# A change to a kernel

A Trainium2 kernel in raw Bass. Each change is traced through the code before it is run; then its result is given, and at the end why.

## The inputs

From the reference program:

~~~python
D_MODEL = 1024
BATCH = 1
SEQ = 1024
DEPTH = 1
CTX_LEN = 256
GRID_W = 64
GLA_HEADS = 4
GLA_DK = 128
GLA_DV = 256
GLA_KW = GLA_HEADS * GLA_DK
GLA_VW = GLA_HEADS * GLA_DV
GATE_RANK = 16
GATE_NORM = 16.0
CHUNK = 64
ROPE_BASE = 10000.0
POOL_WINDOWS = (2, 4, 8, 16)
POOL_GROUPS = 4
POOL_W = D_MODEL
POOL_GW = POOL_W // POOL_GROUPS
EPS = 1e-6
IN_SPLITS = (GLA_KW, GLA_KW, GLA_VW, GLA_VW, GATE_RANK, GATE_RANK, POOL_W, POOL_W, D_MODEL, D_MODEL)
D_IN = 2 * GLA_KW + 2 * GLA_VW + 2 * GATE_RANK + 2 * POOL_W + 2 * D_MODEL
HEAD_DIM = 64
N_HEADS = D_MODEL // HEAD_DIM
N_FOX_HEADS = N_HEADS // 2
N_SB_HEADS = N_HEADS - N_FOX_HEADS
FOX_WIDTH = N_FOX_HEADS * HEAD_DIM
SB_WIDTH = N_SB_HEADS * HEAD_DIM
MIX_WIDTH = FOX_WIDTH + SB_WIDTH
IN_COLS = 3 * FOX_WIDTH + N_FOX_HEADS + 3 * SB_WIDTH
D_FF = ((8 * D_MODEL // 3 + 127) // 128) * 128
CONV_WIDTH = 3
BLOCK_Q = 128
_drawn_inputs = setup_inputs
def setup_inputs(seed=0):
    out = dict(first_inputs(seed))
    for name, value in second_inputs(seed + 1).items():
        if name != "x":
            out[name + "_2"] = value
    return out
def setup_inputs(seed=0):
    import zlib
    import numpy as np
    out = dict(_drawn_inputs(seed))
    spreads = {}
    factors = {'b_mod': 3.776, 'conv_b_2': 5.013}
    for name, (base, spread) in spreads.items():
        noise = np.random.default_rng([zlib.crc32(name.encode()), seed]).standard_normal(out[name].shape)
        drawn = base * np.exp(spread * noise) if base else spread * noise
        out[name] = __import__('jax').numpy.asarray(drawn.astype(out[name].dtype))
    for name, factor in factors.items():
        out[name] = (out[name] * factor).astype(out[name].dtype)
    return out
~~~

## The kernel

This version passes the check below. Parts that the changes do not touch are left out, as marked.

~~~python
import numpy as np
import concourse.bass as bass
from concourse import mybir
F32 = mybir.dt.float32
F32R = mybir.dt.float32r
BF16 = mybir.dt.bfloat16
U8 = mybir.dt.uint8
U16 = mybir.dt.uint16
ALU = mybir.AluOpType
ACT = mybir.ActivationFunctionType
AX = mybir.AxisListType
P = 128
D = 1024
KT = D // P
T = 1024
TT = T // P
TC = 256
NB = 512
EPS = 1e-6
HEADS, DK, DV = 4, 128, 256
# ... lines 21 to 37 left out
DFF = 2816
FT = DFF // P
# ... lines 40 to 67 left out
J_FFN = J_OUT2 + KT
# ... lines 69 to 76 left out
    def mark(self, engine, name, ins, turn=None):
        ins.then_inc(self.sems[engine], 1)
        self.n[engine] += 1
        key = (engine, name) if turn is None else (engine, name, turn)
        assert key not in self.at, key
        self.at[key] = (self.n[engine], self.loop.get(engine))
        return ins
    def value(self, engine, name, turn=None):
# ... lines 85 to 88 left out
        if (engine, name) not in table:
# ... lines 90 to 94 left out
        before, per = self.known.get(loop, (0, 1))
        return before + (n - before) + turn * per
    def wait(self, eng, engine, name, turn=None):
        if type(turn) is int and turn < 0:
            return
        eng.wait_ge(self.sems[engine], self.value(engine, name, turn))
    def wait_last(self, eng, engine, names, turn=None):
        self.wait(eng, engine, max(names, key=lambda name: self.value(engine, name, 0)), turn)
# ... lines 103 to 107 left out
        self.before = self.n[engine]
# ... lines 109 to 115 left out
def program(nc, a, out, known):
    base = (nc.sbuf_base + 511) // 512 * 512
    KB = 1024
    END = 229344 - base
    def sb(name, off, shape, dt=F32):
        return nc.alloc_sbuf_tensor_at(name, shape, dt, offset=base + off)[tuple(slice(None) for _ in shape)]
# ... lines 122 to 145 left out
    S2 = nc.alloc_psum_tensor("S2", [P, 2 * NB], F32)[:, :]
    U2 = nc.alloc_psum_tensor("U2", [P, 2 * NB], F32)[:, :]
# ... lines 148 to 157 left out
    S = Steps(known)
    S.start(nc, ("pe", "act", "dve", "pool"))
    engines = {"pe": nc.tensor, "act": nc.scalar, "dve": nc.vector, "pool": nc.gpsimd}
    def passes(slot, mov, tiles, dst, n_cols=T, late=None):
        return products((w_hi[:, slot], w_lo[:, slot]), mov, tiles, dst, n_cols, late)
    def products(weights, mov, tiles, dst, n_cols, late=None):
# ... lines 164 to 188 left out
        dst, src = w_hi[:, slot, 0:kt, :], w_raw[:, slot, 0:kt, :]
# ... lines 190 to 192 left out
    def split_lo(j, slot, kt=KT):
        nc.gpsimd.wait_ge(w_hi_made, j + 1 - J_GLA)
        nc.gpsimd.tensor_tensor(w_lo[:, slot, 0:kt, :], w_raw[:, slot, 0:kt, :],
                                w_hi[:, slot, 0:kt, :].bitcast(F32), ALU.subtract).then_inc(w_ready, 1)
# ... lines 197 to 237 left out
    rstd = take("x_rstd", [P, TT])
# ... lines 239 to 337 left out
    with nc.Block() as block:
        @block.sync
        def _(sp):
# ... lines 341 to 365 left out
            S.wait(sp, "pool", "gate weights cleared")
# ... lines 367 to 380 left out
        def _(g):
# ... lines 382 to 387 left out
            S.wait(g, "dve", ("ctx low", 1))
# ... lines 389 to 396 left out
        def _(pe):
# ... lines 398 to 433 left out
            S.wait(pe, "dve", ("ctx low", 0))
# ... lines 435 to 443 left out
            S.wait(pe, "dve", "x rstd diagonals")
# ... lines 445 to 447 left out
            S.wait(pe, "dve", ("ctx low", 1))
# ... lines 449 to 524 left out
        def _(act):
# ... lines 526 to 567 left out
            def evac(j):
# ... lines 569 to 571 left out
                if kind == "ctx":
                    src = src[:, 0:TC]
                    if n == 0:
                        src, dst = src[0:2 * RANK], lrc[0:2 * RANK]
                        S.wait(act, "pool", "ctx low rank cleared")
# ... lines 577 to 661 left out
        def _(v):
            def do(name, ins):
                S.mark("dve", name, ins)
                S.wait(v, "dve", name)
# ... lines 666 to 721 left out
            S.wait(v, "pe", "x rstd spread")
# ... lines 723 to 731 left out
            def decay_sums():
                S.wait(v, "pool", "chunk mask")
                for d in range(2):
                    S.wait(v, "act", ("ctx gate logs", d))
# ... lines 736 to 842 left out
        def _(sp):
# ... lines 844 to 851 left out
            S.wait(sp, "pool", "head gate weights cleared")
            def load_gates(h):
                S.wait(sp, "pool", "gate weights", h - 1)
# ... lines 855 to 870 left out
        def _(g):
# ... lines 872 to 876 left out
            def gate_weights(h):
# ... lines 878 to 880 left out
                S.wait(g, "pool", "gate weights' high part", h)
                S.mark("pool", "gate weights", g.tensor_tensor(wuph[2 * R:3 * R], wup_raw[2 * R:3 * R], wuph[2 * R:3 * R].bitcast(F32), ALU.subtract), h)
                S.wait(g, "pool", "gate weights", h)
# ... lines 884 to 892 left out
        def _(pe):
# ... lines 894 to 907 left out
            def gates(h, d):
                S.wait(pe, "pool", "gate weights", h)
                S.wait(pe, "act", "lr high")
                S.wait(pe, "dve", "lr low")
# ... lines 912 to 922 left out
            def last_job(n):
                j = gla_job(HEADS - 1, 9)
                if n == 0:
                    pe.wait_ge(w_ready, j + 1)
                    S.wait(pe, "act", "gate evac 1", HEADS - 1)
# ... lines 928 to 1016 left out
            S.wait(pe, "act", "gate evac 2", HEADS - 1)
# ... lines 1018 to 1027 left out
        def _(act):
# ... lines 1029 to 1089 left out
            def gate(h, i):
# ... lines 1091 to 1096 left out
                S.wait(act, "act", f"gate evac {i}", h)
# ... lines 1098 to 1108 left out
            for h in range(HEADS):
# ... lines 1110 to 1150 left out
                for i in range(4):
                    if not more:
                        for k in ((0, 1), (), (2, 3, 4, 5), (6, 7))[i]:
                            act.wait_ge(b_landed[k], 16)
                            S.mark("act", ("b hi", k), act.activation(H[0][:, k, :], H[1][:, k, :].bitcast(F32), ACT.Copy))
# ... lines 1156 to 1158 left out
                    elif more and i == 1:
# ... lines 1160 to 1171 left out
        def _(v):
            def me(name, h):
                S.wait(v, "dve", name, h)
# ... lines 1175 to 1184 left out
            def logs(h):
                for d in range(2):
                    S.wait(v, "act", f"gate logs {d}", h)
# ... lines 1188 to 1202 left out
            def stage(h, w, first, second):
                if w >= 2:
                    S.wait(v, "pe", f"level {w - 2}" if w > 2 else "keys turned 11", h)
                elif w == 0:
# ... lines 1207 to 1235 left out
            def o_scaled(h):
                S.wait(v, "act", "summed r1", h)
                S.mark("dve", "o rstd", v.reciprocal(o_sq[1], o_sq[1]), h)
                me("o rstd", h)
# ... lines 1240 to 1247 left out
            S.wait(v, "act", "lr of low weights")
            S.mark("dve", "lr sum", v.tensor_tensor(lr_sum, G[J_LR % 2][0:R, :], lr_low, ALU.add))
            S.wait(v, "act", "lr first high")
            S.mark("dve", "lr low", v.tensor_tensor(lr[R:2 * R, :], lr_sum, lr[0:R, :].bitcast(F32), ALU.subtract))
# ... lines 1252 to 1311 left out
        BANKS = [G[0], G[1], S2, U2]
# ... lines 1313 to 1325 left out
        def low_parts(j0, first, pairs, kt=KT):
            with nc.gpsimd.Fori(first, pairs) as i:
                for m in range(2):
                    split_lo(j0 + 2 * i + m, (j0 + m) % 2, kt)
# ... lines 1330 to 1355 left out
        def residual_dve(name, j0, fetched=None, gate=False, squares=True):
# ... lines 1357 to 1361 left out
            with v.Fori(0, KT // 2) as i:
                for m in range(2):
# ... lines 1364 to 1368 left out
                    by = mod[:, bass.ds(16 + k, 1), 0:1].rearrange("p a b -> p (a b)") if gate else 1.0
# ... lines 1370 to 1393 left out
        def _(pe):
            freed = {1: ("act", "gate evac 3", HEADS - 1), 2: ("dve", "placed 7", HEADS - 1), 3: ("act", "summed r1", HEADS - 1)}
# ... lines 1396 to 1403 left out
        def _(act):
            for k in range(KT):
# ... lines 1406 to 1409 left out
                S.mark("act", "a hi", act.activation(A[0][:, k, :], A[1][:, k, :].bitcast(F32), ACT.Copy), k)
            S.wait(act, "dve", "brb job", KT - 1)
            S.enter("act", "bra")
            with act.Fori(0, KT // 2) as i:
                for m in range(2):
# ... lines 1415 to 1418 left out
                    S.mark("act", f"mix hi {m}", act.activation(tile2(H[0], 2 * i + m), bs[:, m, :], ACT.Copy))
# ... lines 1420 to 1430 left out
        def _(v):
            def do(name, ins):
                S.mark("dve", name, ins)
                return name
            def me(name, turn=None):
                S.wait(v, "dve", name, turn)
# ... lines 1437 to 1456 left out
            v.memset(U2, 0.0)
            me(do("out zero", v.memset(S2, 0.0)))
            for k in range(KT):
# ... lines 1460 to 1466 left out
                S.mark("dve", "out scaled sum", v.tensor_tensor(bs[:, 1, :] if end else U2, U2, bs[:, 1, :], ALU.add), k)
# ... lines 1468 to 1484 left out
        assert o <= 64 * KB, o
        o = W0 + 64 * KB
        qt = take("projected", [P, T])
        SETS = [heads_set(0), odd]
        assert o <= W0 + 96 * KB, o
        o = W0 + 96 * KB
# ... lines 1491 to 1508 left out
        E = [G[1], U2]
# ... lines 1510 to 1533 left out
        for s in range(-SHIFT, STEPS):
            q, n = stream(s)
            if n == 1 and q <= ROUNDS:
                for half in range(2):
                    use_u(("v", 2 * (q - 1) + half), ("act", "v copied", 2 * (q - 1) + half))
            if s > TILES and s % TILES == 2:
                use_u(("o", 2 * (s // TILES) - 1), ("act", "outT", 2 * (s // TILES) - 1))
            for c, _, _ in GROUP_AT.get(s, ()):
                use_u(("p", c), ("act", "p copied", c))
# ... lines 1543 to 1560 left out
        tokens = (slice(0, NB), slice(NB, T))
        x3_d, act_d = scratch("x3_d", (KT, P, T)), scratch("act_d", (FT, P, T))
# ... lines 1563 to 1567 left out
        def read_of(k):
            return tokens[0] if k % 2 == 0 else slice(0, T)
        T_raw = sb("sums_raw", W0 + 32 * KB, [P, 4, PAIRS_OF, NB])
        T_hi, T_lo = sb("sums_hi", W0, [P, 4, PAIRS_OF, NB], F32R), sb("sums_lo", W0 + 32 * KB, [P, 4, PAIRS_OF, NB], F32R)
        TERM_AT = (3, 2, 0, 1)
        def hole(x, k):
            return (32 * x + 4 * k + 2) * KB
        SPAN = 2 * KB
        AREA = W0 + 64 * KB
        s0 = J_FFN % 2
        w_hi_at, w_lo_at = (72 + 4 * s0) * KB, (80 + 4 * s0) * KB
        w_hi_other, w_lo_other = (76 - 4 * s0) * KB, (84 - 4 * s0) * KB
        SLOT_AT = {"11": (hole(0, 0), hole(1, 0)), "S4": (hole(0, 2), hole(1, 2)), "12": (hole(0, 4), hole(1, 4)),
                   "S2": (w_hi_at, w_hi_at + SPAN), "S1": (w_lo_at, w_lo_at + SPAN),
                   "S3": (w_hi_other, w_hi_other + SPAN), "22": (w_lo_other, w_lo_other + SPAN)}
        slot_hi = {n: sb(f"up_hi_{n}", at[0], [P, PAIRS_OF, P], F32R) for n, at in SLOT_AT.items()}
# ... lines 1584 to 1590 stand in the diff
        silu_g = sb("silu_gate", AREA + 16 * KB, [P, T])
        made = sb("made", AREA + 24 * KB, [P, 2, T])
        UP_ORDER = ("11", "S4", "12", "S2", "S1", "S3", "22")
        def sums_high(i, js):
            S.mark("act", f"sums' high part {i} {js.start}", nc.scalar.activation(T_hi[:, TERM_AT[i], js], T_raw[:, TERM_AT[i], js], ACT.Copy))
        def sums_low(i, js):
            S.wait(nc.vector, "act", f"sums' high part {i} {js.start}")
            S.mark("dve", f"sums' low part {i} {js.start}", nc.vector.tensor_tensor(T_lo[:, TERM_AT[i], js], T_raw[:, TERM_AT[i], js], T_hi[:, TERM_AT[i], js].bitcast(F32), ALU.subtract))
        def raw_part(p, name):
            m, half = int(name[0]) - 1, int(name[1]) - 1
            return up_raw[p % 2][:, m, :, :].rearrange("p (j e) c -> p j e c", e=2)[:, :, half, :]
        def raw_loaded(eng, p):
            eng.wait_ge(raw_landed[p % 2], 32 * (p // 2) + 32)
        def slab_free(eng, p, name):
            if p:
                S.wait(eng, "pe", f"product {name}", p - 1)
            elif name in ("S2", "S1"):
                eng.wait_ge(gemm_done, J_FFN - 1)
            elif name in ("S3", "22"):
                eng.wait_ge(gemm_done, J_FFN)
        def slab_source(p, name):
            return summed[name] if name[0] == "S" else raw_part(p, name)
        def slab_high(eng, p, name):
            slab_free(eng, p, name)
            if name[0] == "S":
                S.wait(eng, "pool", f"made {name}", p)
            else:
                raw_loaded(eng, p)
            S.mark("act", f"high {name}", eng.activation(slot_hi[name], slab_source(p, name), ACT.Copy), p)
# ... lines 1620 to 1622 left out
        fox = sb("fox_heads", W0 + 32 * KB, [P, HEADS, T])
        OUT_ORDER = (0, 2, 4, 6, 1, 3, 5, 7)
        EARLY_PAIRS = [(G[1], G[0], U2)[k % 3] for k in range(KT)]
        LATE_PAIRS = [(U2, G[1], G[0])[i % 3] for i in range(KT - 2)] + [G[1], U2]
# ... lines 1627 to 1663 left out
        def _(g):
# ... lines 1665 to 1680 left out
            for s in range(-TILES - SHIFT, STEPS - TILES):
# ... lines 1682 to 1684 left out
                j = J_ATT + 3 * q + {1: 1, 7: 2, 12: 3}.get(n, KT * KT)
# ... lines 1686 to 1691 left out
                S.mark("pool", "heads hi", g.tensor_tensor(chunks(A[0][:, k, :]), chunks(A[1][:, k, :].bitcast(F32)), ones.unsqueeze(1).to_broadcast([P, TT, P]), ALU.mult), k)
                S.wait(g, "pool", "heads hi", k)
                S.mark("pool", "heads lo", g.tensor_tensor(A[1][:, k, :], A[1][:, k, :].bitcast(F32), A[0][:, k, :].bitcast(F32), ALU.subtract), k)
# ... lines 1695 to 1701 stand in the diff
                    heads_low(2 * m - 3)
        @block.tensor
        def _(pe):
# ... lines 1705 to 1729 left out
            def piece(q, p):
# ... lines 1731 to 1733 left out
                if part == 0:
# ... lines 1735 to 1738 left out
                    elif q or h > 3:
# ... lines 1740 to 1746 left out
                elif part == 2:
# ... lines 1748 to 1750 left out
            def scores(g):
# ... lines 1752 to 1754 left out
                if g < 2:
                    S.wait(pe, "act", ("rstd12 copied", "rstd1 copied")[g], 1)
# ... lines 1757 to 1760 left out
                if g % TILES == 0:
                    S.wait(pe, "act", "k high", r)
                    S.wait(pe, "dve", "k low", r)
# ... lines 1764 to 1779 left out
            def values(g):
# ... lines 1781 to 1785 left out
                elif g % 4 == 0:
                    S.wait(pe, "dve", "out", g // 4 - 1)
                if g % TILES == 0:
                    S.wait(pe, "act", "v copied", 2 * r + 1)
                for c, b0, n in GROUP_AT[g]:
                    S.wait(pe, "act", "p copied", c)
# ... lines 1792 to 1844 left out
            def early(k):
# ... lines 1846 to 1849 left out
                elif k == 1:
                    S.wait(pe, "dve", "out", STEPS // 4 - 1)
                elif k == 2:
# ... lines 1853 to 1882 left out
        def _(act):
# ... lines 1884 to 1887 left out
            def rstd_copied(name, dst, bank):
                S.wait(act, "pe", f"{name} spread")
                for n in range(2):
                    S.mark("act", f"{name} copied", act.activation(dst[:, n * NB:(n + 1) * NB], bank[:, n * NB:(n + 1) * NB], ACT.Copy), n)
            act.wait_ge(gemm_done, J_FL + 1)
            S.mark("act", "f of low weights", act.activation(OT[0:S_HEADS, :], G[0][FL_LOW, :], ACT.Copy))
# ... lines 1894 to 1904 left out
            def w_high(j):
                act.wait_ge(w_landed[j % 2], 16 * (j // 2 + 1 - J_GLA // 2))
                act.wait_ge(gemm_done, j - 1)
                S.mark("act", "w high", act.activation(w_hi[:, j % 2], w_raw[:, j % 2], ACT.Copy), j)
            def q_high(q, hh):
# ... lines 1910 to 1913 left out
                act.activation(Qh[hh][other_rows(hh), :], qt[own_rows(hh), :], ACT.Copy)
                S.mark("act", f"q high {hh}", act.activation(Qh[hh][own_rows(hh), :], qt[own_rows(hh), :], ACT.Copy), q)
            def k_high(q):
                Ks = SETS[q % 2][2]
                S.wait(act, "dve", "evac", 6 * q + 3)
                for hh in range(2):
                    ins = act.activation(Ks[hh][own_rows(hh), :], qt[own_rows(hh), :], ACT.Copy)
                S.mark("act", "k high", ins, q)
            def v_copied(r):
                v = SETS[r % 2][3]
                S.wait(act, "pe", "values", ROUND_GROUPS * (r - 1) - 1)
                for half in range(2):
                    S.wait(act, "pe", "v turned", 2 * r + half)
                    S.mark("act", "v copied", act.activation(v[:, 4 * half:4 * half + 4, :], blocks_of(bank_of_u(("v", 2 * r + half)), 4), ACT.Copy), 2 * r + half)
            def probs_copied(g):
                for c, _, n in GROUP_AT[g]:
                    S.wait(act, "pe", "turned", c)
                    S.wait(act, "pe", "values", c - 2)
                    S.mark("act", "p copied", act.activation(pT[c % 2][:, 0:n, :], blocks_of(bank_of_u(("p", c)), n), ACT.Copy), c)
# ... lines 1933 to 1959 left out
            def heads_high(k, src):
                S.mark("act", "heads hi", act.activation(A[0][:, k, :], src, ACT.Copy), k)
# ... lines 1962 to 2011 left out
            S.mark("act", "sb spread", act.activation(gs[:, 1, :], S2, ACT.Copy))
# ... lines 2013 to 2016 left out
            S.mark("act", "fox spread", act.activation(gs[:, 0, :], S2, ACT.Copy))
            def parts_high(m):
                split_hi(act, J_OUT2 + m, (J_OUT2 + m) % 2, (J_OUT2 + m) // 2 + 1)
            for m in range(2, HEADS):
                parts_high(m)
                for k in (2 * m - 4, 2 * m - 3):
                    S.wait(act, "dve", "fox normed", k)
                    S.mark("act", "fox hi", act.activation(A[0][:, k, :], fox[:, k, :], ACT.Copy), k)
# ... lines 2025 to 2031 left out
            parts_high(HEADS + 1)
            for i, k in enumerate(OUT_ORDER):
# ... lines 2034 to 2041 stand in the diff
                    sums_high(1, slice(0, 3))
                    S.wait(act, "dve", "out2 last 1")
                    high(k, tokens[1], "out2 last hi 1")
# ... lines 2045 to 2047 left out
                    high(k, tokens[0], "out2 last hi 0")
# ... lines 2049 to 2051 left out
                if i == 7:
                    S.wait(act, "pe", "product 11", 0)
                    S.mark("act", "first product", act.activation(first_product, G[1][:, 0:NB], ACT.Copy), 0)
                if i:
                    S.wait(act, "dve", "out2 sum", OUT_ORDER[i - 1])
                S.mark("act", "out2 square", act.activation(bs[:, 1, :], X2[:, k, :], ACT.Square), k)
                if i < 7:
# ... lines 2059 to 2067 stand in the diff
        def _(v):
            def do(name, ins, turn=None):
                S.mark("dve", name, ins, turn)
                return name
            def me(name, turn=None):
                S.wait(v, "dve", name, turn)
# ... lines 2074 to 2084 left out
            def diagonals(name, dst, rstd):
                do(f"{name} diagonals", v.tensor_tensor(dst.rearrange("p (t c) -> p t c", c=P), ident.unsqueeze(1).to_broadcast([P, TT, P]),
                                                        rstd.unsqueeze(2).to_broadcast([P, TT, P]), ALU.mult))
            diagonals("rstd12", bs[:, 0, :], ss[:, 1, :])
            diagonals("rstd1", bs[:, 1, :], ss[:, 0, :])
            S.wait(v, "act", "rstd12 copied", 1)
            v.wait_ge(gemm_done, J_FL + 1)
            g8, l8, F8 = ON.rearrange("p t d -> p (t d)")[0:S_HEADS, :], OT[0:S_HEADS, :], fwork[0:S_HEADS, :]
            S.wait(v, "act", "f of low weights")
# ... lines 2094 to 2102 left out
            def evac(q, h):
# ... lines 2104 to 2106 left out
                elif m == 1:
                    S.wait(v, "act", "q high 1", q)
                    me("q low", q)
                else:
                    S.wait(v, "act", "k high", q)
                    me("k low", q)
# ... lines 2113 to 2119 left out
            def q_low(q):
# ... lines 2121 to 2126 left out
                do("q low", ins, q)
            def k_low(q):
# ... lines 2129 to 2132 left out
                do("k low", ins, q)
            def chain(g):
# ... lines 2135 to 2137 left out
                if x == "f":
# ... lines 2139 to 2141 left out
                    elif tt == 0:
# ... lines 2143 to 2145 left out
                    do("first", v.tensor_tensor_reduce(out=p, in0=(masked_sums if mask_in_sums(g) else fsum[hh])[:, 0:w], in1=Z[g % 2][:, 0:w], scale=1.0, scalar=1e30,
                                                       op0=ALU.add, op1=ALU.min, accum_out=mn[:, g % 2, :]), g)
# ... lines 2148 to 2152 left out
                    do("first", v.tensor_tensor_scan(left[:, T - w:T][:, ::-1], n_[:, 0:w][:, ::-1], n_[:, 0:w], 1.0, ALU.mult, ALU.bypass), g)
# ... lines 2154 to 2175 left out
            for s in range(-TILES - SHIFT, STEPS + 1):
# ... lines 2177 to 2202 left out
                if s == STEPS - 1:
                    S.wait(v, "act", "sb root")
                    do("sb rstd", v.reciprocal(ss[:, 0, :], ss[:, 0, :]))
                    me("sb rstd")
# ... lines 2207 to 2211 left out
            do("fox rstd", v.reciprocal(ss[:, 1, :], ss[:, 1, :]))
            me("fox rstd")
# ... lines 2214 to 2239 left out
            def first_sums(j):
                S.wait(v, "act", "x3 scaled", 2 * j)
                x = X2[:, 2 * j, :]
                do("sums 0", v.tensor_tensor(T_raw[:, TERM_AT[0], j, :], x[:, tokens[0]], x[:, tokens[1]], ALU.subtract), j)
            def second_sums(j):
                k = 2 * j + 1
                me("sums 0", j)
                do("sums 1", v.scalar_tensor_tensor(T_raw[:, TERM_AT[1], j, :], X2[:, k, tokens[1]], ffn_gain(k), T_raw[:, TERM_AT[0], j, :], ALU.mult, ALU.add), j)
# ... lines 2248 to 2250 left out
            def last_half(n):
                k = OUT_ORDER[-1]
                do(f"out2 last {n}", v.tensor_tensor(X2[:, k, tokens[n]], X2[:, k, tokens[n]], LATE_PAIRS[-1][:, tokens[n]], ALU.add))
# ... lines 2254 to 2276 left out
            for n in (1, 0):
                out2_low(OUT_ORDER[-1], tokens[n], f"out2 last lo {n}")
# ... lines 2279 to 2283 left out
        ROWS = range(LAST_F + 1)
        AHEAD = 3
        END_P = FT - 1
# ... lines 2287 to 2293 stand in the diff
        orow = [sb("out_rows0", W0 + 40 * KB, [P, D]), sb("out_rows1", W0 + 44 * KB, [P, D])]
        squared = sb("rows_squared", W0 + 48 * KB, [P, 2, NB])
        rows_landed, fin_landed = [sem(f"down_rows_landed{f}") for f in ROWS], sem("final_row_landed")
        tile_landed, x3_landed = [sem(f"act_landed{k}") for k in range(KT)], [sem(f"x3_landed{k}") for k in range(KT)]
        PAIRS = [S2, U2, G[1]]
        halves = (slice(0, NB), slice(NB, D))
        ROW_AT = [((4 * (6 + f)) * KB, (32 + 4 * (6 + f)) * KB) for f in range(2)] + \
                 [(AREA + (32 + 8 * f) * KB, AREA + (36 + 8 * f) * KB) for f in range(2)] + \
                 [(W0 + 4 * f * KB, W0 + (32 + 4 * f) * KB) for f in range(2)]
# ... lines 2303 to 2306 left out
        def bank_of(p, i):
            return BANK[((0, 1, 2, 3), (2, 1, 3, 0), (3, 1, 0, 2))[p % 3][i]]
        BANK_AT = {"11": 0, "S4": 2, "12": 0, "S2": 1, "S1": 3, "S3": 1, "22": 0}
        SUM_AT = {"S1": TERM_AT[0], "S2": TERM_AT[1], "S3": TERM_AT[2], "22": TERM_AT[3]}
        def up_moving(name, x, j):
            if name == "11":
                return H[x][:, 2 * j, tokens[0]]
            if name in ("12", "S4"):
                return H[x][:, 2 * j + 1, tokens[0 if name == "12" else 1]]
# ... lines 2316 to 2324 left out
        def _(sp):
            def load_up(p):
# ... lines 2327 to 2335 stand in the diff
                S.wait(sp, "dve", "act made", p)
                sp.dma_start(act_d[p], made[:, p % 2, :]).then_inc(act_stored[p % 2], 16)
            def load_tile(t):
                (_, low), f = group_tile(t)
                act_in_memory(sp, f)
                sp.dma_start(low[:, t % KT, :].bitcast(F32), act_d[f]).then_inc(tile_landed[t % KT], 16)
# ... lines 2342 to 2347 left out
            for p in range(END_P):
                if p + 2 < FT:
# ... lines 2350 to 2356 stand in the diff
            for t in range(6):
                load_tile(t)
            S.wait(sp, "pool", "low S1", END_P)
            load_tile(6)
            load_tile(7)
            store_act(END_P - 1)
            def load_x3(k):
                if k >= KT - 2:
                    act_in_memory(sp, END_P - KT + 1 + k)
                sp.dma_start(X2[:, k, :], x3_d[k]).then_inc(x3_landed[k], 16)
            load_down(2)
            S.wait(sp, "dve", "value sum", END_P)
# ... lines 2369 to 2371 left out
            S.wait(sp, "pe", "product 22", END_P)
            load_tile(KT)
            store_act(END_P)
# ... lines 2375 to 2377 left out
            for jj in range(4, DOWN_JOBS):
# ... lines 2379 to 2381 left out
                elif jj == KT + 2:
# ... lines 2383 to 2398 left out
        def _(g_):
            def made_sum(p, name, first, second, op):
                if name in ("S3", "S4"):
                    slab_free(g_, p, name)
                else:
                    S.wait(g_, "pool", f"low {name}", p - 1)
                S.mark("pool", f"made {name}", g_.tensor_tensor(summed[name], first, second, op), p)
            def low(p, name):
                S.wait(g_, "act", f"high {name}", p)
                S.mark("pool", f"low {name}", g_.tensor_tensor(slot_lo[name], slab_source(p, name), slot_hi[name].bitcast(F32), ALU.subtract), p)
# ... lines 2409 to 2411 left out
            def down_low(jj):
                split_lo(J_DOWN + jj, (J_DOWN + jj) % 2)
            def first_made(p):
                raw_loaded(g_, p)
# ... lines 2416 to 2436 stand in the diff
                down_low(jj)
                if KT + 2 <= jj < KT + 6:
                    row_low(jj - KT - 2)
            row_low(4)
# ... lines 2441 to 2449 stand in the diff
                        S.wait(pe, *last_sums)
                    for w, x in ((slot_hi, 0), (slot_hi, 1), (slot_lo, 0)):
                        mm = pe.matmul(dst, w[name][:, j, :], up_moving(name, x, j), start=first and j == 0 and w is slot_hi and x == 0,
                                       stop=j == PAIRS_OF - 1 and w is slot_lo, skip_group_check=not first)
                S.mark("pe", f"product {name}", mm, p)
            def sums_ready(i):
                S.wait(pe, "dve", f"sums' low part {i} 0")
                return "dve", f"sums' low part {i} 3"
            S.wait(pe, "dve", "out2 lo", KT - 2)
            S.wait(pe, "dve", "out2 job", 5)
            product(0, "11")
# ... lines 2461 to 2466 stand in the diff
            product(0, "S2", sums_ready(1))
            product(0, "S3", sums_ready(2))
            S.wait(pe, "act", "gate copied")
            product(0, "22", sums_ready(3))
            S.wait(pe, "dve", "out2 sum", KT - 1)
            for t in range(TT):
# ... lines 2473 to 2480 stand in the diff
                    S.wait(pe, "dve", "out2 diagonals")
                    S.mark("pe", "out2 spread", over_features(halves_of(S2), bs[:, 0, :]))
                S.wait(pe, "act", "first product", p)
                product(p, "12")
                S.wait(pe, "dve", "u3", p - 1)
                product(p, "S2")
                S.wait(pe, "dve", "value sum", p - 1)
# ... lines 2488 to 2494 stand in the diff
                parts, _ = group_tile(jj)
                pe.wait_ge(w_ready, j + 1)
# ... lines 2497 to 2507 left out
            for jj in range(DOWN_JOBS):
                down(jj, ("dve", "down job", jj - 2) if jj >= 2 else ("dve", ("value half", "value first")[jj == 0], END_P))
# ... lines 2510 to 2549 left out
        @block.scalar
        def _(act):
# ... lines 2552 to 2565 stand in the diff
                S.wait(act, "dve", "conv 0", p)
                S.wait(act, "dve", "act made", p - 1)
                S.mark("act", "silu", act.activation(silu_g, y[0], ACT.Silu), p)
            def tile_high(t):
                parts, _ = group_tile(t)
                act.wait_ge(tile_landed[t % KT], 16 * (t // KT) + 16)
                S.mark("act", "tile hi", act.activation(parts[0][:, t % KT, :], parts[1][:, t % KT, :].bitcast(F32), ACT.Copy), t)
# ... lines 2573 to 2575 left out
            def row_high(f):
                act.wait_ge(rows_landed[f], 16)
                S.mark("act", f"row hi {f}", act.activation(row_hi[f], row_raw[f], ACT.Copy))
# ... lines 2579 to 2584 stand in the diff
            for js in (slice(0, 3), slice(3, 4)):
                sums_high(3, js)
            S.wait(act, "pe", "product 12", 0)
            S.mark("act", "gate copied", act.activation(un[:, 0, tokens[0]], bank_of(0, 0), ACT.Copy))
            S.wait(act, "dve", "sums 2", 2)
# ... lines 2590 to 2610 stand in the diff
                slabs_high(p + 1, UP_ORDER[5:])
                silu(p)
            first_copied(END_P)
            tap(END_P - 1, 1)
            for t in range(2):
                tile_high(t)
            S.wait(act, "pe", "product S2", END_P)
# ... lines 2618 to 2620 left out
            S.wait(act, "pe", "product 22", END_P)
# ... lines 2622 to 2624 left out
            tap(END_P, 0)
            silu(END_P)
            tap(END_P, 1)
# ... lines 2628 to 2637 left out
            def x_rows(t):
# ... lines 2639 to 2641 left out
                S.mark("act", f"x rows {t}", act.activation(xr[t % 2], G[0], ACT.Copy))
            x_rows(0)
            for t in range(TT):
# ... lines 2645 to 2654 left out
                S.wait(act, "dve", f"rstd {t}")
                S.mark("act", f"staged {t}", act.activation(orow[t % 2][:, halves[0]], orow[t % 2][:, halves[0]], ACT.Identity, scale=rN[:, t:t + 1]))
        @block.vector
        def _(v):
            def do(name, ins, turn=None):
                S.mark("dve", name, ins, turn)
                return name
            def me(name, turn=None):
                S.wait(v, "dve", name, turn)
            def third_sums(j):
                k = 2 * j + 1
                do("sums 2", v.scalar_tensor_tensor(T_raw[:, TERM_AT[2], j, :], X2[:, k, tokens[1]], ffn_gain(k), X2[:, k - 1, tokens[1]], ALU.mult, ALU.subtract), j)
            def fourth_sums(j):
                k = 2 * j + 1
                do("sums 3", v.scalar_tensor_tensor(T_raw[:, TERM_AT[3], j, :], X2[:, k, tokens[0]], ffn_gain(k), T_raw[:, TERM_AT[1], j, :], ALU.mult, ALU.subtract), j)
# ... lines 2670 to 2684 left out
            def first_pair():
                S.wait(v, "pe", "product S3", 0)
                do("u2", v.tensor_tensor(u2, first_product, bank_of(0, 1), ALU.add), 0)
                me("u2", 0)
                do("u3", v.tensor_tensor(u3, u2, U2[:, tokens[0]], ALU.add), 0)
                do("u4", v.tensor_tensor(u2, u2, bank_of(0, 3), ALU.subtract), 0)
                me("u4", 0)
                do("third", v.tensor_tensor(un[:, 0, tokens[1]], u2, bank_of(0, 2), ALU.add), 0)
                me("u3", 0)
                v.wait_ge(x3_stored[3], 16)
                do("value first", v.tensor_tensor(un[:, 1, tokens[1]], u3, bank_of(0, 3), ALU.subtract), 0)
                S.wait(v, "act", "out2 root")
                do("out2 rstd", v.reciprocal(rN, rN))
                me("out2 rstd")
                do("out2 diagonals", v.tensor_tensor(bs[:, 0, :].rearrange("p (t c) -> p t c", c=P), ident.unsqueeze(1).to_broadcast([P, TT, P]),
                                                     rN.unsqueeze(2).to_broadcast([P, TT, P]), ALU.mult))
                S.wait(v, "pe", "product 22", 0)
                do("value sum", v.tensor_tensor(un[:, 1, tokens[0]], u3, bank_of(0, 0), ALU.add), 0)
                S.wait(v, "act", "rstd copied")
                me("third", 0)
                do("gate half", v.tensor_tensor(un[:, 0, :], un[:, 0, :], rt, ALU.mult), 0)
                me("value sum", 0)
                me("value first", 0)
                do("value half", v.tensor_tensor(un[:, 1, :], un[:, 1, :], rt, ALU.mult), 0)
# ... lines 2709 to 2715 stand in the diff
                do("u2", v.tensor_tensor(u2, first_product, bank_of(p, 1), ALU.add), p)
            def third(p):
                S.wait(v, "pe", "product S1", p)
                me("u2", p)
                do("u4", v.tensor_tensor(u2, u2, bank_of(p, 3), ALU.subtract), p)
                me("u4", p)
                do("third", v.tensor_tensor(u2, u2, bank_of(p, 2), ALU.add), p)
            def gate_half(p):
                me("third", p)
                do("gate half", v.tensor_tensor(un[:, 0, tokens[1]], u2, rt[:, tokens[1]], ALU.mult), p)
            def gate_second(p):
                third(p)
                gate_half(p)
            def value_second(p):
                S.wait(v, "pe", "product S3", p)
                do("u3", v.tensor_tensor(u3, first_product, bank_of(p, 1), ALU.add), p)
                me("u3", p)
                S.wait(v, "act", "tap 1", p - 1)
                do("value first", v.tensor_tensor(un[:, 1, tokens[1]], u3, bank_of(p, 3), ALU.subtract), p)
            def value_first(p):
                S.wait(v, "pe", "product 22", p)
                do("value sum", v.tensor_tensor(un[:, 1, tokens[0]], u3, bank_of(p, 0), ALU.add), p)
                me("value sum", p)
                me("value first", p)
                do("value half", v.tensor_tensor(un[:, 1, :], un[:, 1, :], rt, ALU.mult), p)
            def conv(p, m):
                S.wait(v, "act", f"tap {m}", p)
                k, x, dst = p + m * FT, un[:, m, :], y[m]
                do(f"near {m}", v.scalar_tensor_tensor(dst[:, 1:T], x[:, 0:T - 1], conv_col(2, k), dst[:, 1:T], ALU.mult, ALU.add), p)
                me(f"near {m}", p)
                do(f"conv {m}", v.scalar_tensor_tensor(dst[:, 2:T], x[:, 0:T - 2], conv_col(1, k), dst[:, 2:T], ALU.mult, ALU.add), p)
            def product_made(p):
                S.wait(v, "act", "silu", p)
                me("conv 1", p)
                if p >= 2:
                    act_in_memory(v, p - 2)
                elif p == 1:
# ... lines 2753 to 2759 left out
            me("gate half", 0)
            conv(0, 0)
            me("conv 0", 0)
            gate_first(1)
            second_sum(1)
            conv(0, 1)
            gate_second(1)
            me("conv 1", 0)
# ... lines 2768 to 2770 left out
            conv(1, 0)
            for p in range(2, END_P):
                gate_first(p)
                conv(p - 1, 1)
# ... lines 2775 to 2778 left out
                conv(p, 0)
                value_first(p)
            gate_first(END_P)
            conv(END_P - 1, 1)
            second_sum(END_P)
            product_made(END_P - 1)
            tile_low(0)
            third(END_P)
            tile_low(1)
            value_second(END_P)
            for t in range(2, KT):
                tile_low(t)
            gate_half(END_P)
            value_first(END_P)
            conv(END_P, 0)
            conv(END_P, 1)
            product_made(END_P)
# ... lines 2796 to 2803 left out
            for t in range(TT):
# ... lines 2805 to 2818 left out
                do(f"rstd {t}", v.reciprocal(rN[:, t:t + 1], rN[:, t:t + 1]))
                S.wait(v, "dve", f"rstd {t}")
# ... lines 2821 to 2828 left out
def layout(inputs):
# ... lines 2830 to 2835 left out
    return {
# ... lines 2837 to 2850 left out
        "w_up_2": slabs(one["w_up_2"], [f * P + m * DFF for f in range(FT) for m in range(2)]),
# ... lines 2852 to 2891 left out
~~~

## The check

Each version is built for the chip and then run in the instruction-level simulator with its race detector on. The run must end, and the outputs must be finite and agree with the reference within bounds. A version can fail by a data race, a semaphore race, a deadlock, NaN or inf, wrong values, a read of memory that it has not written, or a refusal by the build. The simulator fills memory that was never written with NaN and refuses most reads of bytes that still belong to an earlier tile.

## Change 1, to the kernel above

~~~diff
--- before.py
+++ after.py
@@ -1584,7 +1584,7 @@
         slot_lo = {n: sb(f"up_lo_{n}", at[1], [P, PAIRS_OF, P], F32R) for n, at in SLOT_AT.items()}
         summed = {"S1": sb("up_sum_1", hole(0, 6), [P, PAIRS_OF, P]), "S2": sb("up_sum_2", hole(1, 6), [P, PAIRS_OF, P])}
         summed |= {n: sb(f"up_sum_{n}", SLOT_AT[n][1], [P, PAIRS_OF, P]) for n in ("S3", "S4")}
-        up_raw = [sb("up_raw0", 64 * KB, [P, 2, KT, P]), sb("up_raw1", AREA + 32 * KB, [P, 2, KT, P])]
+        up_raw = [sb("up_raw0", AREA + 32 * KB, [P, 2, KT, P]), sb("up_raw1", 64 * KB, [P, 2, KT, P])]
         first_product = sb("first_product", AREA + 48 * KB, [P, NB])
         u2, u3 = sb("sum_u2", AREA, [P, NB]), sb("sum_u3", AREA + 2 * KB, [P, NB])
         un = sb("up_normed", AREA + 8 * KB, [P, 2, T])
@@ -1695,7 +1695,7 @@
             def heads_low(k):
                 S.wait(g, "act", "fox hi", k)
                 S.mark("pool", "fox lo", g.tensor_tensor(A[1][:, k, :], fox[:, k, :], A[0][:, k, :].bitcast(F32), ALU.subtract), k)
-            for m in range(2, KT):
+            for m in range(2, HEADS + 2):
                 split_lo(J_OUT2 + m, (J_OUT2 + m) % 2)
                 if m < HEADS:
                     heads_low(2 * m - 4)
@@ -2034,8 +2034,6 @@
                 if i in (2, 4):
                     parts_high(HEADS + i // 2 + 1)
                 if i == 7:
-                    for name in ("S1", "S2"):
-                        slab_high(act, 0, name)
                     S.wait(act, "dve", "sums 0", 3)
                     sums_high(0, slice(3, 4))
                     S.wait(act, "dve", "sums 1", 2)
@@ -2059,9 +2057,9 @@
                     high(k, read_of(k), "out2 hi", k)
                 if 2 <= i < 6:
                     scaled(OUT_ORDER[i - 2])
+                for name in {2: ("11", "S4"), 3: ("12",), 6: ("S2", "S1")}.get(i, ()):
+                    slab_high(act, 0, name)
                 if i == 6:
-                    for name in ("11", "S4", "12"):
-                        slab_high(act, 0, name)
                     S.wait(act, "dve", "sums 0", 2)
                     sums_high(0, slice(0, 3))
         @block.vector
@@ -2287,7 +2285,7 @@
         J_DOWN = J_FFN
         DOWN_JOBS = LAST * KT
         rt = bs[:, 1, :]
-        y = [U2, S2]
+        y = [S2, U2]
         fin_row = sb("final_row", W0 + 8 * KB, [P, D])
         yr = [sb("y_rows0", W0 + 12 * KB, [P, D]), sb("y_rows1", W0 + 16 * KB, [P, D])]
         xr = [sb("x_rows0", W0 + 20 * KB, [P, D]), sb("x_rows1", W0 + 24 * KB, [P, D])]
@@ -2327,9 +2325,9 @@
                 if p >= 2:
                     S.wait(sp, "pool", "low 22", p - 2)
                 elif p == 0:
+                    S.wait(sp, "dve", "out2 with sb", KT - 1)
+                else:
                     sp.wait_ge(w_ready, J_FFN)
-                else:
-                    S.wait(sp, "dve", "out2 with sb", KT - 1)
                 for m in range(2):
                     sp.dma_start(up_raw[p % 2][:, m, :, :], slab(w_up, 2 * p + m)).then_inc(raw_landed[p % 2], 16)
             def store_act(p):
@@ -2350,7 +2348,7 @@
                     load_up(p + 2)
                 if p < END_P - 1:
                     store_act(p)
-            S.wait(sp, "pool", "low 22", END_P - 1)
+            S.wait(sp, "pool", "low 22", END_P)
             load_down(0)
             load_down(1)
             S.wait(sp, "pe", "product 12", END_P)
@@ -2416,21 +2414,34 @@
                 made_sum(p, "S1", raw_part(p, "21"), raw_part(p, "22"), ALU.add)
                 S.wait(g_, "pool", "made S1", p)
                 made_sum(p, "S2", summed["S1"], raw_part(p, "11"), ALU.subtract)
-            for p in range(FT):
-                if p != 1:
-                    first_made(p)
-                low(p, "11")
+            def fourth_made(p):
                 S.wait(g_, "pool", "made S2", p)
                 made_sum(p, "S4", raw_part(p, "12"), summed["S2"], ALU.subtract)
-                low(p, "S4")
-                low(p, "12")
-                low(p, "S2")
-                low(p, "S1")
-                if p == 0:
-                    first_made(1)
+            def slab_lows(p, names):
+                for name in names:
+                    low(p, name)
+            first_made(0)
+            fourth_made(0)
+            low(0, "11")
+            split_lo(J_FFN - 2, (J_FFN - 2) % 2)
+            low(0, "S4")
+            low(0, "12")
+            split_lo(J_FFN - 1, (J_FFN - 1) % 2)
+            low(0, "S2")
+            low(0, "S1")
+            first_made(1)
+            made_sum(0, "S3", raw_part(0, "11"), raw_part(0, "21"), ALU.subtract)
+            low(1, "11")
+            low(0, "S3")
+            low(0, "22")
+            for p in range(1, FT):
+                if p > 1:
+                    first_made(p)
+                    low(p, "11")
+                fourth_made(p)
+                slab_lows(p, ("S4", "12", "S2", "S1"))
                 made_sum(p, "S3", raw_part(p, "11"), raw_part(p, "21"), ALU.subtract)
-                low(p, "S3")
-                low(p, "22")
+                slab_lows(p, ("S3", "22"))
             S.wait(g_, "pe", "product S1", END_P)
             down_low(0)
             for jj in range(1, DOWN_JOBS):
@@ -2441,9 +2452,10 @@
             row_low(5)
         @block.tensor
         def _(pe):
+            first_banks = {(0, "S3"): U2[:, tokens[0]], (1, "11"): U2[:, tokens[1]], (1, "12"): U2[:, tokens[1]]}
             def product(p, name, last_sums=None):
                 S.wait(pe, "pool", f"low {name}", p)
-                dst = U2[:, tokens[0]] if (p, name) == (0, "S3") else bank_of(p, BANK_AT[name])
+                dst = first_banks.get((p, name), bank_of(p, BANK_AT[name]))
                 first = name not in ("12", "S3") or (p, name) == (0, "S3")
                 for j in range(PAIRS_OF):
                     if last_sums and j == PAIRS_OF - 1:
@@ -2461,6 +2473,7 @@
             product(0, "S1", sums_ready(0))
             S.wait(pe, "dve", "out2 last lo 1")
             product(0, "S4")
+            product(1, "11")
             S.wait(pe, "dve", "out2 last lo 0")
             S.wait(pe, "act", "first product", 0)
             product(0, "12")
@@ -2473,8 +2486,9 @@
                 mm = pe.matmul(S2[:, t:t + 1], bs[:, 0, t * P:(t + 1) * P], ones[:, 0:1], start=True, stop=True)
             S.mark("pe", "out2 summed", mm)
             for p in range(1, FT):
-                S.wait(pe, "dve", "third", p - 1)
-                product(p, "11")
+                if p > 1:
+                    S.wait(pe, "dve", "third", p - 1)
+                    product(p, "11")
                 S.wait(pe, "dve", "value first", p - 1)
                 product(p, "S4")
                 if p == 1:
@@ -2488,7 +2502,7 @@
                 product(p, "S1")
                 S.wait(pe, "dve", "u2", p)
                 product(p, "S3")
-                S.wait(pe, "dve", "gate first", p)
+                S.wait(pe, "dve", "third" if p == 1 else "gate first", p - 1 if p == 1 else p)
                 product(p, "22")
             def down(jj, freed):
                 j = J_DOWN + jj
@@ -2552,14 +2566,14 @@
             def first_copied(p):
                 S.wait(act, "pe", "product 11", p)
                 S.wait(act, "dve", "u3", p - 1)
-                S.mark("act", "first product", act.activation(first_product, bank_of(p, 0), ACT.Copy), p)
+                S.mark("act", "first product", act.activation(first_product, U2[:, tokens[1]] if p == 1 else bank_of(p, 0), ACT.Copy), p)
             def tap(p, m):
                 S.wait(act, "dve", ("gate half", "value half")[m], p)
                 S.wait(act, "dve", "act made", p - 1)
                 if m == 0:
                     S.wait(act, "act", "silu", p - 1)
-                elif p == 0:
-                    S.wait(act, "act", "rstd copied")
+                if p == 0:
+                    S.wait(act, *(("dve", "gate first", 1) if m else ("act", "rstd copied")))
                 k = p + m * FT
                 S.mark("act", f"tap {m}", act.activation(y[m], un[:, m, :], ACT.Identity, bias=conv_col(0, k), scale=conv_col(3, k)), p)
             def silu(p):
@@ -2579,6 +2593,7 @@
             def slabs_high(p, names):
                 for name in names:
                     slab_high(act, p, name)
+            slab_high(act, 1, "11")
             slabs_high(0, UP_ORDER[5:])
             for j in range(PAIRS_OF):
                 S.wait(act, "dve", "sums 3", j)
@@ -2590,21 +2605,23 @@
             sums_high(2, slice(0, 3))
             S.wait(act, "dve", "sums 2", 3)
             sums_high(2, slice(3, 4))
-            slabs_high(1, UP_ORDER)
+            slabs_high(1, UP_ORDER[1:])
             S.wait(act, "pe", "out2 summed")
             S.mark("act", "out2 root", act.activation(rN, S2[:, 0:TT], ACT.Sqrt, scale=1.0 / D, bias=epsc))
             first_copied(1)
             S.wait(act, "pe", "out2 spread")
             S.mark("act", "rstd copied", act.activation(rt, S2, ACT.Copy))
             tap(0, 0)
+            slabs_high(2, UP_ORDER[:5])
             tap(0, 1)
-            slabs_high(2, UP_ORDER[:5])
             silu(0)
             tap(1, 0)
             slabs_high(2, UP_ORDER[5:])
+            first_copied(2)
             silu(1)
             for p in range(2, END_P):
-                first_copied(p)
+                if p > 2:
+                    first_copied(p)
                 tap(p - 1, 1)
                 slabs_high(p + 1, UP_ORDER[:5])
                 tap(p, 0)
@@ -2709,7 +2726,8 @@
             def gate_first(p):
                 S.wait(v, "pe", "product 12", p)
                 S.wait(v, "act", "tap 0", p - 1)
-                do("gate first", v.tensor_tensor(un[:, 0, tokens[0]], bank_of(p, 0), rt[:, tokens[0]], ALU.mult), p)
+                me("conv 0", p - 1)
+                do("gate first", v.tensor_tensor(un[:, 0, tokens[0]], U2[:, tokens[1]] if p == 1 else bank_of(p, 0), rt[:, tokens[0]], ALU.mult), p)
             def second_sum(p):
                 S.wait(v, "pe", "product S2", p)
                 S.wait(v, "act", "first product", p)
~~~

### Trace

1. The hunks in order.
 - `up_raw` pair swaps places: even p at AREA+32 KB, odd p at 64 KB.
 - Attention-side pool loop stops at m = 5, so J_OUT2+6 and +7 (J_FFN-2, J_FFN-1) are not split there.
 - Act: p = 0 slab highs move from i = 6, 7 to i = 2, 3, 6.
 - `y` becomes [S2, U2].
 - `load_up` waits swap; the wait before `load_down(0)` becomes "low 22" END_P.
 - Pool up loop reordered, with two `split_lo` calls inside and `low(1, "11")` early.
 - PE: `first_banks` puts (1, "11") and (1, "12") in U2's second half; product(1, "11") comes before product(0, "12"); "22" of p = 1 waits on "third" 0.
 - Act: `first_copied(1)` reads U2; tap(0, 1) waits on "gate first" 1; `slab_high(act, 1, "11")` is early; slabs_high(2) comes before tap(0, 1); first_copied(2) comes before silu(1).
 - DVE: `gate_first` waits on "conv 0" and reads U2 at p = 1.

2. Buffer swap. One `up_raw` is 2·8·128·4 = 8 KB. The 64 KB place needs "w_ready" J_FFN, and AREA+32 KB needs "out2 with sb". With the swap p = 0 takes the second wait and p = 1 the first, each still matched to its place. END_P = FT-1 = 21 is odd, so the last tile at 64 KB is now p = 21 rather than 20. `load_down(0)` was released at "low 22" 20; does it now overwrite live bytes? The wait became END_P, and low 22 of 21 is the last raw read on the pool, after act's high 22 of 21. Closed.

3. Could that later wait hang? Low 22 of 21 needs act's `slabs_high(p + 1, UP_ORDER[5:])` at p = 20, which precedes tile_high(0). Its PE need is product 22 of 20. None of these needs a tile load.

4. Missing splits. After m = 5 the pool runs first_made(0), fourth_made(0), low(0,"11"), split J_FFN-2, low S4, low 12, split J_FFN-1, low S2, S1. Together 4 + 2 splits finish the eight jobs, in job order, so `w_ready` values keep their meaning.

5. Does act meet that order? At i = 2, parts_high(6) comes first, then high 11 and S4 at the end. "made S4" 0 precedes low 11 on the pool, and the raw data for p = 0 hangs on "out2 with sb" 7 rather than on the two late splits. At i = 3 comes high 12. At i = 4 comes parts_high(7), after which split J_FFN-1 can run, following low 12. At i = 6, high S2 and S1 wait on gemm_done J_FFN-1, the job whose slot they take; that job's split followed low 11, already served at i = 2. No cycle appears. The order of earlier entries on the sp queue is left out, so whether anything before load_up(0) needs a later act step cannot be read.

6. Early writes to the holes: hole(0,0), (0,2), (0,4) and the S1, S2 sums at hole 6 lie in second halves of even k. `read_of` gives even k only tokens[0], and `up_moving` reads only tokens[0] of even k. The early high writes collide with neither. Earlier users of those bytes lie in left-out lines.

7. Pool around p = 1. first_made(1) needs raw 1, released by w_ready J_FFN, which the pool has just given. Its S1 waits on low S1 of 0, S2 on low S2 of 0. made S3 of 0 waits gemm_done J_FFN. Then low(1,"11") waits on act's high 11 of 1, which waits on product 11 of 0, so both weight slots are free. Act reaches it after i = 7, whose printed PE need is product 11 of 0. Only then does act do high S3 of 0, which pool wants next. Orders agree.

8. PE: product(0,"11"), S1, S4, then product(1,"11") into U2[:, 512:1024]. Is U2 still holding k = 7's output? LATE_PAIRS[-1] is U2, and last_half(1) reads its second half. PE has waited on "out2 last lo 1", which derives from that result. Even if last_half(0) still read the first half: U2 is 4 KB, so that is the other 2 KB bank. The Trainium skill's PSUM page says different banks do not collide.

9. Accumulation. product(1,"11") has start at its first matmul; product(1,"12") accumulates in the same bank. Between them product(0,"S3") starts a group in U2's first half. The PSUM page says a first matmul clears only its own bank on the written quadrants, so the partial sum's bits survive. PE waits on act "first product" 1 before product 12 of 1, so the read of the 11 part is ordered.

10. Who else touches U2? u3 of 0 reads the first half, in an earlier DVE instruction than "gate first" 1. gate_first(1) reads the second half after product 12. tap(0,1) then writes all of U2 through y[1]: does it arrive early? Its condition with m = 1, p = 0 selects ("dve", "gate first", 1). That covers both halves. tap(0,0) writes S2 after "rstd copied", act's last read of S2, and PE's spread is finished by then.

11. Product 22 of 1 goes to bank_of(1,0) = BANK[2], no longer holding 11 and 12 of p = 1. Its last occupant is S4 of p = 0, bank_of(0,2), read by "third" 0, which is the new wait. For p = 2, 11 uses BANK[3] = bank_of(1,2), waiting on third 1; S1 uses BANK[2], waiting on "value sum" 1, the reader of 22.

12. Act order: tap(0,0), then slabs_high(2, first five), needing products 11 to S1 of p = 1, then tap(0,1). Does product S1 of 1 depend on tap(0,1)? Besides pool's lows, PE waits on value first 0, out2 diagonals, first product 1, u3 0 and value sum 0: first product 1 is act's copy ahead of tap(0,0), the others are from first_pair. The raw load for p = 2 waits on low 22 of 0 and precedes store_act(0), while made S4 of 2 follows pool's low 22 of 1, whose high is already done. Of the taps, gate_first(1) needs only tap 0 of 0. No cycle.

13. first_copied(2) before silu(1): it needs product 11 of 2 (third 1) and u3 1. Act has already issued tap(1,0) and taps of 0, and neither third 1 nor u3 1 needs silu(1). first_product is overwritten only after u3 1, with u2 1 earlier on DVE. A middle trip, p = 10, copies once at the loop top; the guard `if p > 2` skips only p = 2, so no copy is doubled.

14. The end with swapped y: later users of S2 and U2 are in left-out lines, and so is the bank choice of the down jobs; down jobs from jj = 2 wait on down job jj-2. The printed DVE order ends conv and product_made(END_P) before the left-out stretch. Nothing printed contradicts it.

15. Forecast: no fault follows from the printed lines. The riskiest new access is tap(0,1) writing U2 over the p = 1 gate result, closed by the wait on "gate first" 1; next is product(1,"11") into U2, closed by "out2 last lo 1". Residual risk lies in the left-out sp order and earlier owners of the holes. The version is expected to pass.

Verdict before the run: it passes the check (chance of passing: 79 in 100).

### Result

The version passed the check. It also gave the right result on a Trainium2 chip.

## Why change 1 passed

A near version failed with a data race:

~~~text
PsumBankConflict: PSUM bank conflict (core 0): Activation WRITE(U2) and the earlier PE WRITE(U2) both use PSUM bank 7, partitions 0-31, and nothing orders them: the earlier instruction is PE instruction #8549 and engine Activation is only synchronized with PE instructions through #8537.
Prior Instruction I-17048 :  PE Matmult out=[dt.float32@U2_set+512:[[1024, 128], [1, 512]]] in=[dt.float32r@H_hi_49_set+7168:[[8192, 128], [1, 512]], dt.float32r@up_lo_12_8728_set+384:[[512, 128], [1, 128]]] start_tensor_calc=False stop_tensor_calc=True tile_size=(128, 128) tile_position=(0, 0)  update:S[pe_steps]++1
[cut]
~~~

From that version to this one:

~~~diff
--- before.py
+++ after.py
@@ -2286,5 +2286,5 @@
         DOWN_JOBS = LAST * KT
         rt = bs[:, 1, :]
-        y = [U2, S2]
+        y = [S2, U2]
         fin_row = sb("final_row", W0 + 8 * KB, [P, D])
         yr = [sb("y_rows0", W0 + 12 * KB, [P, D]), sb("y_rows1", W0 + 16 * KB, [P, D])]
@@ -2573,6 +2573,6 @@
                 if m == 0:
                     S.wait(act, "act", "silu", p - 1)
-                elif p == 0:
-                    S.wait(act, "act", "rstd copied")
+                if p == 0:
+                    S.wait(act, *(("dve", "gate first", 1) if m else ("act", "rstd copied")))
                 k = p + m * FT
                 S.mark("act", f"tap {m}", act.activation(y[m], un[:, m, :], ACT.Identity, bias=conv_col(0, k), scale=conv_col(3, k)), p)
@@ -2613,6 +2613,6 @@
             S.mark("act", "rstd copied", act.activation(rt, S2, ACT.Copy))
             tap(0, 0)
+            slabs_high(2, UP_ORDER[:5])
             tap(0, 1)
-            slabs_high(2, UP_ORDER[:5])
             silu(0)
             tap(1, 0)
@@ -2727,4 +2727,5 @@
                 S.wait(v, "pe", "product 12", p)
                 S.wait(v, "act", "tap 0", p - 1)
+                me("conv 0", p - 1)
                 do("gate first", v.tensor_tensor(un[:, 0, tokens[0]], U2[:, tokens[1]] if p == 1 else bank_of(p, 0), rt[:, tokens[0]], ALU.mult), p)
             def second_sum(p):
~~~

The easiest place to break is U2's second half. It now holds products "11" and "12" of p = 1 until "gate first" 1 reads it, and a tap of p = 0 also writes all of U2.

In the near version `y = [U2, S2]`, so tap(0, 0) wrote U2. On act it followed "rstd copied", which is ordered only behind PE's "out2 spread". PE issues product(1, "12") next, and its only condition on act in the PE loop, "first product" 1, had already been met; `product` also waits for pool's "low 12" 1, which orders nothing on act.

The message fits this. The PE write is to U2+512. Its operands at +7168 and +384 are k = 7 and j = 3, and it is the stop matmul of "12". Act was synchronised through #8537, and #8549 is 12 later, the 4·3 matmuls of one product. The message does not name the tap; in the printed code act writes U2 there only through tap(p, 0), and tap(1, 0) follows act's wait for product "12" of p = 1 in `slabs_high(2, UP_ORDER[:5])`, which leaves tap(0, 0).

A wait for "gate first" 1 in tap(0, 0), with `y` unchanged, would close a cycle, since `gate_first` waits on "tap 0" of p - 1. With `y = [S2, U2]` the U2 writer is tap(0, 1), and `("dve", "gate first", 1) if m` holds it until DVE has read the bank, which itself follows "product 12" 1. Tap(0, 0) now writes S2, after act's own last read of it.

The trace in hindsight. The forecast was right, and step 10 decided it: it asked whether tap(0,1) reaches U2 early and closed that with the wait on "gate first" 1, the same hazard that the near version's message reports. Steps 8 and 9 recount correctly: the two halves of U2 are separate 2 KB banks, and a start in one leaves the other's bits. Step 11's banks, BANK[2] for p = 1 and BANK[3] for p = 2, also recount.

Step 13 rested partly on left-out lines, since the place of value_second(1) is not printed. Steps 5, 6 and 14 name their own unseen lines: the sp queue's earlier entries, earlier owners of the holes, and the down jobs' banks. The passing run settles these doubts for the simulator, and the chip result was also right.

To carry over. When a product is moved early into a bank that another stage uses as a work buffer, find every later writer of that bank and check that its wait covers the reader of the moved product without a cycle; here that also required swapping the two work buffers.
